# A change to a kernel

A Trainium2 kernel in Tile. Each change is traced through the code before it is run; then its result is given, and at the end why.

## The reference

~~~python
import math
import jax, jax.numpy as jnp
from jax import lax
import numpy as np
D_MODEL = 1024
BATCH = 1
SEQ = 2048
DEPTH = 1
GRID_W = 64
ROPE_THETA = 10000.0
Q_BLOCK = 128
EPS = 1e-6
MLA_HEADS = 8
Q_LORA = 384
KV_LORA = 256
MLA_NOPE = 64
MLA_ROPE = 32
MLA_V = 64
MLA_QK = MLA_NOPE + MLA_ROPE
GQA_HEADS = 8
GQA_KV_HEADS = 2
GQA_HD = 64
IN_SPLITS = (Q_LORA, KV_LORA, MLA_ROPE, GQA_HEADS * GQA_HD, GQA_KV_HEADS * GQA_HD, GQA_KV_HEADS * GQA_HD)
IN_WIDTH = sum(IN_SPLITS)
MLA_OUT = MLA_HEADS * MLA_V
GQA_OUT = GQA_HEADS * GQA_HD
MIX_WIDTH = MLA_OUT + GQA_OUT
D_FF = int(math.ceil((8 * D_MODEL / 3) / 256) * 256)
kernel_name = "hybrid_mla_gqa_axial_encoder_block"
def rmsnorm(x, g):
    xf = x.astype(jnp.float32)
    y = xf * lax.rsqrt(jnp.mean(xf * xf, axis=-1, keepdims=True) + EPS)
    return (y * g.astype(jnp.float32)).astype(x.dtype)
def axial_angles(rows, d_rot):
    d_ax = d_rot // 2
    inv = ROPE_THETA ** (-(jnp.arange(0, d_ax, 2, dtype=jnp.float32) / d_ax))
    row = jnp.repeat(jnp.arange(rows, dtype=jnp.float32), GRID_W)
    col = jnp.tile(jnp.arange(GRID_W, dtype=jnp.float32), rows)
    return row[:, None] * inv[None, :], col[:, None] * inv[None, :]
def rotate(x, ang):
    n = x.shape[-1] // 2
    c = jnp.cos(ang)[:, None, :].astype(x.dtype)
    s = jnp.sin(ang)[:, None, :].astype(x.dtype)
    x1, x2 = x[..., :n], x[..., n:]
    return jnp.concatenate([x1 * c - x2 * s, x1 * s + x2 * c], axis=-1)
def axial_rope(x, ang_r, ang_c):
    d_ax = x.shape[-1] // 2
    return jnp.concatenate([rotate(x[..., :d_ax], ang_r), rotate(x[..., d_ax:], ang_c)], axis=-1)
def blocked_attention(q, k, v, scale):
    B, S, H, D = q.shape
    Hk = k.shape[2]
    G = H // Hk
    Dv = v.shape[-1]
    nb = S // Q_BLOCK
    kf = k.astype(jnp.float32)
    vf = v.astype(jnp.float32)
    qb = q.reshape(B, nb, Q_BLOCK, Hk, G, D).transpose(1, 0, 3, 4, 2, 5)
    def one_block(qblk):
        s = jnp.einsum('bkgqd,bskd->bkgqs', qblk.astype(jnp.float32), kf) * scale
        p = jax.nn.softmax(s, axis=-1)
        return jnp.einsum('bkgqs,bskd->bkgqd', p, vf)
    o = lax.map(one_block, qb)
    o = o.transpose(1, 0, 4, 2, 3, 5).reshape(B, S, H * Dv)
    return o.astype(q.dtype)
def setup_inputs(seed: int = 0) -> dict:
    key = jax.random.key(seed)
    ks = jax.random.split(key, 20)
    L = DEPTH
    def w(k, shape, fan_in):
        return jax.random.normal(k, shape, jnp.float32) * (fan_in ** -0.5)
    def gain(k, n):
        return 1.0 + 0.02 * jax.random.normal(k, (L, n), jnp.float32)
    return {
        "x": jax.random.normal(ks[0], (BATCH, SEQ, D_MODEL), jnp.float32),
        "norm1_g": gain(ks[1], D_MODEL),
        "w_in": w(ks[2], (L, D_MODEL, IN_WIDTH), D_MODEL),
        "q_a_norm_g": gain(ks[3], Q_LORA),
        "w_q_b": w(ks[4], (L, Q_LORA, MLA_HEADS * MLA_QK), Q_LORA),
        "kv_a_norm_g": gain(ks[5], KV_LORA),
        "w_kv_b": w(ks[6], (L, KV_LORA, MLA_HEADS * (MLA_NOPE + MLA_V)), KV_LORA),
        "mla_q_norm_g": gain(ks[7], MLA_QK),
        "mla_k_norm_g": gain(ks[8], MLA_QK),
        "gqa_q_norm_g": gain(ks[9], GQA_HD),
        "gqa_k_norm_g": gain(ks[10], GQA_HD),
        "mla_out_norm_g": gain(ks[11], MLA_OUT),
        "gqa_out_norm_g": gain(ks[12], GQA_OUT),
        "w_o": w(ks[13], (L, MIX_WIDTH, D_MODEL), MIX_WIDTH),
        "norm2_g": gain(ks[14], D_MODEL),
        "w_gate": w(ks[15], (L, D_MODEL, D_FF), D_MODEL),
        "w_up": w(ks[16], (L, D_MODEL, D_FF), D_MODEL),
        "w_down": w(ks[17], (L, D_FF, D_MODEL), D_FF),
    }
def reference(x, norm1_g, w_in, q_a_norm_g, w_q_b, kv_a_norm_g, w_kv_b,
              mla_q_norm_g, mla_k_norm_g, gqa_q_norm_g, gqa_k_norm_g,
              mla_out_norm_g, gqa_out_norm_g, w_o, norm2_g, w_gate, w_up, w_down):
    B, S, _ = x.shape
    rows = S // GRID_W
    ang_r_mla, ang_c_mla = axial_angles(rows, MLA_ROPE)
    ang_r_gqa, ang_c_gqa = axial_angles(rows, GQA_HD)
    offsets = list(np.cumsum(IN_SPLITS)[:-1])
    for l in range(DEPTH):
        h = rmsnorm(x, norm1_g[l])
        p = h @ w_in[l]
        cq, ckv, kpe, gq, gk, gv = jnp.split(p, offsets, axis=-1)
        cq = rmsnorm(cq, q_a_norm_g[l])
        q_a = (cq @ w_q_b[l]).reshape(B, S, MLA_HEADS, MLA_QK)
        ckv = rmsnorm(ckv, kv_a_norm_g[l])
        kv = (ckv @ w_kv_b[l]).reshape(B, S, MLA_HEADS, MLA_NOPE + MLA_V)
        k_nope, v_a = kv[..., :MLA_NOPE], kv[..., MLA_NOPE:]
        k_pe = jnp.broadcast_to(kpe[:, :, None, :], (B, S, MLA_HEADS, MLA_ROPE))
        k_a = jnp.concatenate([k_nope, k_pe], axis=-1)
        q_a = rmsnorm(q_a, mla_q_norm_g[l])
        k_a = rmsnorm(k_a, mla_k_norm_g[l])
        q_a = jnp.concatenate([q_a[..., :MLA_NOPE], axial_rope(q_a[..., MLA_NOPE:], ang_r_mla, ang_c_mla)], axis=-1)
        k_a = jnp.concatenate([k_a[..., :MLA_NOPE], axial_rope(k_a[..., MLA_NOPE:], ang_r_mla, ang_c_mla)], axis=-1)
        o_a = blocked_attention(q_a, k_a, v_a, MLA_QK ** -0.5)
        q_b = rmsnorm(gq.reshape(B, S, GQA_HEADS, GQA_HD), gqa_q_norm_g[l])
        k_b = rmsnorm(gk.reshape(B, S, GQA_KV_HEADS, GQA_HD), gqa_k_norm_g[l])
        v_b = gv.reshape(B, S, GQA_KV_HEADS, GQA_HD)
        q_b = axial_rope(q_b, ang_r_gqa, ang_c_gqa)
        k_b = axial_rope(k_b, ang_r_gqa, ang_c_gqa)
        o_b = blocked_attention(q_b, k_b, v_b, GQA_HD ** -0.5)
        mixed = jnp.concatenate([rmsnorm(o_a, mla_out_norm_g[l]), rmsnorm(o_b, gqa_out_norm_g[l])], axis=-1)
        x = x + mixed @ w_o[l]
        h2 = rmsnorm(x, norm2_g[l])
        x = x + (jax.nn.silu(h2 @ w_gate[l]) * (h2 @ w_up[l])) @ w_down[l]
    return x
_drawn_inputs = setup_inputs
def setup_inputs(seed=0):
    import zlib
    import numpy as np
    out = dict(_drawn_inputs(seed))
    spreads = {}
    factors = {'q_a_norm_g': 5.767,
     'kv_a_norm_g': 2.945,
     'mla_q_norm_g': 5.577,
     'mla_k_norm_g': 4.836,
     'gqa_q_norm_g': 4.744,
     'gqa_k_norm_g': 4.756,
     'mla_out_norm_g': 5.149,
     'gqa_out_norm_g': 5.424,
     'norm2_g': 5.124}
    for name, (base, spread) in spreads.items():
        noise = np.random.default_rng([zlib.crc32(name.encode()), seed]).standard_normal(out[name].shape)
        drawn = base * np.exp(spread * noise) if base else spread * noise
        out[name] = __import__('jax').numpy.asarray(drawn.astype(out[name].dtype))
    for name, factor in factors.items():
        out[name] = (out[name] * factor).astype(out[name].dtype)
    return out
~~~

## The kernel

This version passes the check below. Parts that the changes do not touch are left out, as marked.

~~~python
import math
from contextlib import ExitStack
import numpy as np
import concourse.bass as bass
import concourse.tile as tile
from concourse import mybir
from concourse.masks import make_identity
from concourse._compat import with_exitstack
F32 = mybir.dt.float32
F32R = mybir.dt.float32r
BF16 = mybir.dt.bfloat16
AF = mybir.ActivationFunctionType
# ... lines 13 to 16 left out
P = 128
S = 2048
NT = S // P
D = 1024
KD = D // P
QL, KVL, ROPE, NOPE, QK, VD = 384, 256, 32, 64, 96, 64
H = 8
HD = 64
GKV = 2
FF = 2816
NF = FF // P
NP = NF // 2
EPS = 1e-6
GRID_W = 64
TAB = 2 * HD + 2 * ROPE
VW = 130
CH = 512
NCH = S // CH
# ... lines 35 to 44 left out
):
# ... lines 46 to 50 left out
    dram = ctx.enter_context(tc.tile_pool(name="dram", bufs=1, space=DRAM))
    const = ctx.enter_context(tc.tile_pool(name="const", bufs=1))
    d_qh = dram.tile([H, QK, S], F32, name="d_qh")
    d_ql = dram.tile([H, QK, S], F32, name="d_ql")
    d_kh = dram.tile([H, QK, S], F32, name="d_kh")
    d_kl = dram.tile([H, QK, S], F32, name="d_kl")
# ... lines 57 to 60 left out
    d_v = dram.tile([H + GKV, P, NT, VW], F32, name="d_v")
    d_one = dram.tile([1, S], F32, name="d_one")
    d_x1 = dram.tile([NT, P, D], F32, name="d_x1")
    d_h = dram.tile([NCH, P, KD, CH], F32, name="d_h")
    d_s = dram.tile([2, 7, P, KD // 2, CH], F32, name="d_s")
    d_a = dram.tile([2, 7, NP, P, CH], F32, name="d_a")
    d_w = dram.tile([7, NP, P, CH], F32, name="d_w")
    ident = const.tile([P, P], F32, name="ident")
    make_identity(nc, ident)
    uid = [0]
    pools = {}
    BANKS = {"sc": 4, "mx": 2, "px": 1, "py": 1}
    TURN = ["sc", "mx", "px", "sc", "sc", "mx", "sc", "py"]
    turn = [0]
    def pst(tag=None):
        uid[0] += 1
        if "a" in pools:
            return pools["a"].tile([P, CH], F32, tag="pa", name=f"pa_{uid[0]}")
        if tag is None:
            tag = TURN[turn[0] % len(TURN)]
            turn[0] += 1
        return pools["b"].tile([P, CH], F32, tag=tag, name=f"{tag}_{uid[0]}", bufs=BANKS[tag])
    def store(dst, src):
        nc.sync.dma_start(dst, src.bitcast(F32))
    def fetch(dst, src):
        nc.sync.dma_start(dst.bitcast(F32), src)
    NG = 23
    C_QA, C_KVA, C_MO, C_GO, C_N2, C_Q, C_K, C_IN = 0, 3, 5, 9, 13, 21, 22, 23
    gcol = const.tile([P, NG + KD], F32, name="gcol")
# ... lines 90 to 95 left out
    def load_gains():
# ... lines 97 to 99 left out
        nc.sync.dma_start(grow[C_Q:C_Q + 1, 0:NOPE], mla_q_norm_g[:, 0:NOPE])
        nc.sync.dma_start(grow[C_K:C_K + 1, 0:NOPE], mla_k_norm_g[:, 0:NOPE])
# ... lines 102 to 104 left out
    def rstd_of(dst, v):
        uid[0] += 1
        t = small.tile([P, 16], F32, tag="rt", name=f"rt_{uid[0]}")[:, 0:dst.shape[-1]]
        nc.scalar.activation(out=t, in_=v, func=AF.Sqrt)
        nc.vector.reciprocal(dst, t)
        nc.vector.tensor_tensor(out=v, in0=v, in1=dst, op=ALU.mult)
        nc.vector.scalar_tensor_tensor(out=t, in0=v, scalar=-0.5, in1=dst, op0=ALU.mult, op1=ALU.mult)
        nc.vector.scalar_tensor_tensor(out=dst, in0=t, scalar=1.5, in1=dst, op0=ALU.add, op1=ALU.mult)
    def rstd(dst, src, mul, add):
        uid[0] += 1
        v = small.tile([P, 16], F32, tag="rv", name=f"rv_{uid[0]}")[:, 0:dst.shape[-1]]
        nc.vector.tensor_scalar(out=v, in0=src, scalar1=mul, scalar2=add, op0=ALU.mult, op1=ALU.add)
        rstd_of(dst, v)
    def split_w(hi, lo, raw, col):
        nc.scalar.activation(out=hi, in_=raw, func=AF.Copy, scale=gcol[:, col:col + 1])
        nc.vector.scalar_tensor_tensor(out=lo, in0=raw, scalar=gcol[:, col:col + 1], in1=hi,
                                       op0=ALU.mult, op1=ALU.subtract)
    def mm3(dst, ah, al, bh, bl, first, last):
        nc.tensor.matmul(dst, ah, bh, start=first, stop=False)
        nc.tensor.matmul(dst, ah, bl, start=False, stop=False)
        nc.tensor.matmul(dst, al, bh, start=False, stop=last)
    def transpose_split(hi, lo, src, n):
        for b0 in range(0, n, 4):
            m = min(4, n - b0)
            tp = pst()
            for j in range(m):
                nc.tensor.transpose(tp[:, j * P:(j + 1) * P], src[:, (b0 + j) * P:(b0 + j + 1) * P], ident)
            hv = hi[:, b0:b0 + m, :].rearrange("p a b -> p (a b)")
            lv = lo[:, b0:b0 + m, :].rearrange("p a b -> p (a b)")
            nc.scalar.copy(hv, tp[:, 0:m * P])
            nc.vector.tensor_tensor(out=lv, in0=tp[:, 0:m * P], in1=hv, op=ALU.subtract)
# ... lines 136 to 143 left out
    a1 = a_rest.enter_context(tc.tile_pool(name="a1", bufs=1, side="right"))
    a2 = a_rest.enter_context(tc.tile_pool(name="a2", bufs=2, side="right"))
    pools["a"] = a_ps.enter_context(tc.tile_pool(name="pa", bufs=8, space=PSUM))
    def gain_cols(src, c, n):
        gps = pst()
        nc.tensor.transpose(gps[:, 0:n], src, ident[:n, :n])
        nc.vector.tensor_copy(gcol[:, c:c + n], gps[:, 0:n])
# ... lines 151 to 156 left out
    wkl = [aw.tile([P, H * P], F32R, name=f"wkl{k}") for k in range(2)]
    STB = 3
    slots = [("stg", a2, 2)] * 2 + [("st", a1, STB)] * STB
    slot = [0]
    def load_w(w, k, c0, hi, lo, col):
        tag, pool, bufs = slots[slot[0] % len(slots)]
        slot[0] += 1
        n = hi.shape[-1]
        raw = pool.tile([P, n], F32, tag=tag, name=f"raw_{col}_{k}_{c0}", bufs=bufs)
# ... lines 166 to 171 stand in the diff
        nc.sync.dma_start(xt, x[t * P:(t + 1) * P, :])
    def a_tab(t):
        d = st[t]
        d["tab"] = tab = a2.tile([P, TAB], F32, tag="tab", name=f"tab_{t}", bufs=3)
        nc.sync.dma_start(tab, rope_tab[t * P:(t + 1) * P, :])
    def a_t1(t, part):
        d = st[t]
        if part == 0:
            d["ss"] = ss = a2.tile([P, 4], F32, tag="ss", name=f"ss_{t}", bufs=3)
            junk = a1.tile([P, D], F32, tag="junk", name=f"jx_{t}")
            nc.scalar.activation(out=junk, in_=d["x"], func=AF.Square, accum_out=ss[:, 0:1])
            d["xh"] = a1.tile([P, KD, P], F32R, tag="xh", name=f"xh_{t}", bufs=2)
            d["xl"] = a1.tile([P, KD, P], F32R, tag="xl", name=f"xl_{t}", bufs=2)
        ks = slice(4 * part, 4 * part + 4)
# ... lines 186 to 188 left out
    def a_p(ts, chunks):
        for t in ts:
            for nm, c0, n in chunks:
                st[t][nm] = pst()
# ... lines 193 to 195 left out
        for k, t, (nm, c0, n) in todo:
            d = st[t]
# ... lines 198 to 200 left out
            if k < KD - 1 or nm not in ("pc", "pk"):
                continue
            ss, pt = d["ss"], d[nm]
            junk = a1.tile([P, D], F32, tag="junk", name=f"j{nm}_{t}")
# ... lines 205 to 211 left out
            for b0, b1, m, c in sums:
                nc.scalar.activation(out=junk[:, b0:b1], in_=pt[:, b0:b1], func=AF.Square, scale=m ** -0.5,
                                     accum_out=ss[:, c:c + 1])
    def a_scal1(t):
        d = st[t]
        d["r"] = r = a2.tile([P, 8], F32, tag="r", name=f"r_{t}", bufs=3)
        rstd(r[:, 0:1], d["ss"][:, 0:1], 1.0 / D, EPS)
        nc.vector.tensor_tensor(out=r[:, 1:2], in0=r[:, 0:1], in1=r[:, 0:1], op=ALU.mult)
        tab = d["tab"]
        for nm, g in (("tq", ggq), ("tk", ggk)):
            d[nm] = tg = a2.tile([P, 2 * HD], F32, tag=nm, name=f"{nm}_{t}")
            nc.gpsimd.tensor_tensor(out=tg[:, 0:HD], in0=tab[:, 0:HD], in1=g, op=ALU.mult)
# ... lines 224 to 226 left out
            for f in range(2):
                nc.gpsimd.tensor_tensor(out=tv[:, :, f, :], in0=sv[:, :, f, :], in1=gv[:, :, 1 - f, :], op=ALU.mult)
    def a_scal2(t):
        d = st[t]
        ss, r = d["ss"], d["r"]
        rstd(r[:, 5:7], ss[:, 1:3], r[:, 1:2], EPS)
        nc.vector.tensor_scalar(out=r[:, 4:5], in0=ss[:, 3:4], scalar1=r[:, 1:2], scalar2=EPS,
                                op0=ALU.mult, op1=ALU.add)
        nc.vector.tensor_scalar(out=r[:, 5:7], in0=r[:, 5:7], scalar1=r[:, 0:1], scalar2=None,
                                op0=ALU.mult)
        d["r2"] = r2 = a2.tile([P, 2], F32, tag="r2", name=f"r2_{t}", bufs=3)
        nc.vector.tensor_tensor(out=r2, in0=r[:, 5:7], in1=r[:, 5:7], op=ALU.mult)
    def rope(dst, src, cc, sn, nh, dim, nm, eng=None):
        eng = eng or nc.gpsimd
        t1 = a1.tile([P, H, HD], F32, tag="t1", name=f"t1_{nm}")
        t2 = a1.tile([P, H, HD], F32, tag="t2", name=f"t2_{nm}")
        n = dim // 4
        shp = [P, nh, dim]
        eng.tensor_tensor(out=t1[:, 0:nh, 0:dim], in0=src, in1=_bc(cc, 1, shp), op=ALU.mult)
        sv = src.rearrange("p h (a f n) -> p h a f n", a=2, f=2)
        tv = t2[:, 0:nh, 0:dim].rearrange("p h (a f n) -> p h a f n", a=2, f=2)
        nv = sn.rearrange("p (a f n) -> p a f n", a=2, f=2)
        for f in range(2):
            nc.gpsimd.tensor_tensor(out=tv[:, :, :, f, :], in0=sv[:, :, :, 1 - f, :],
                                    in1=_bc(nv[:, :, f, :], 1, [P, nh, 2, n]), op=ALU.mult)
        eng.tensor_tensor(out=dst, in0=t1[:, 0:nh, 0:dim], in1=t2[:, 0:nh, 0:dim], op=ALU.add)
    def head_sums(dst, src, nh, dim, nm, n):
        junk = a1.tile([P, D], F32, tag="junk", name=f"jh_{nm}")
        jv = junk[:, 0:nh * dim].rearrange("p (h d) -> p h d", d=dim)
        nc.scalar.activation(out=jv, in_=src, func=AF.Square, scale=n ** -0.5)
        nc.vector.tensor_reduce(out=dst, in_=jv, axis=AX.X, op=ALU.add)
    def scaled(dst, src, r, hs, nh, dim):
        nc.vector.scalar_tensor_tensor(out=dst, in0=src, scalar=r, in1=_bc(hs, 2, [P, nh, dim]),
                                       op0=ALU.mult, op1=ALU.mult)
    def a_gqa(t):
        d = st[t]
        r = d["r"]
        d["gqo"] = gqo = a1.tile([P, H, HD], F32, tag="gqo", name=f"gqo_{t}", bufs=2)
        d["gko"] = gko = a1.tile([P, GKV, HD], F32, tag="gko", name=f"gko_{t}", bufs=2)
# ... lines 266 to 275 left out
    def a_gv(t):
        d = st[t]
        r = d["r"]
        d["vst"] = vst = a2.tile([P, H + GKV, VW], F32R, tag="stg", name=f"vst_{t}")
        nc.gpsimd.memset(vst[:, :, P:VW].bitcast(F32), 1.0)
        gv = d["pv"][:, P:2 * P].rearrange("p (h d) -> p h d", d=VD)
        nc.scalar.activation(out=vst[:, H:, VD:P], in_=gv, func=AF.Copy, scale=r[:, 0:1])
        nc.vector.scalar_tensor_tensor(out=vst[:, H:, 0:VD], in0=gv, scalar=r[:, 0:1],
                                       in1=vst[:, H:, VD:P], op0=ALU.mult, op1=ALU.subtract)
    def a_t3(t):
        d = st[t]
        d["ch"] = a1.tile([P, 5, P], F32R, tag="ch", name=f"ch_{t}")
        d["cl"] = a1.tile([P, 5, P], F32R, tag="cl", name=f"cl_{t}")
        transpose_split(d["ch"], d["cl"], d["craw"], 5)
    def a_q(t):
# ... lines 291 to 297 stand in the diff
        nc.gpsimd.tensor_tensor(out=kp[:, 0, :], in0=kp[:, 0, :], in1=r[:, 0:1].to_broadcast([P, ROPE]), op=ALU.mult)
        rope(kp, kp, cc, sn, 1, ROPE, f"kp{t}")
        nh = H // 2
        qv = []
        for j in range(2):
            pt = pst()
            for k in range(3):
                mm3(pt[:, 0:nh * QK], d["ch"][:, k, :], d["cl"][:, k, :],
                    wqh[k][:, j * nh * QK:(j + 1) * nh * QK], wql[k][:, j * nh * QK:(j + 1) * nh * QK],
                    k == 0, k == 2)
            qv.append(pt[:, 0:nh * QK].rearrange("p (h d) -> p h d", d=QK))
            head_sums(hs[:, j * nh:(j + 1) * nh], qv[j], nh, QK, f"q{t}_{j}", QK)
        rstd(hs, hs, r2[:, 0:1], EPS)
        for j in range(2):
            hsl = slice(j * nh, (j + 1) * nh)
            scaled(qo[:, hsl, :], qv[j], r[:, 5:6], hs[:, hsl], nh, QK)
        nc.gpsimd.tensor_tensor(out=qo[:, :, NOPE:QK], in0=qo[:, :, NOPE:QK],
                                in1=_bc(grq, 1, [P, H, ROPE]), op=ALU.mult)
        rope(qo[:, :, NOPE:QK], qo[:, :, NOPE:QK], cc, sn, H, ROPE, f"q{t}")
# ... lines 317 to 323 stand in the diff
        for j in range(2):
            pt = pst()
            for k in range(2):
                mm3(pt, d["ch"][:, 3 + k, :], d["cl"][:, 3 + k, :],
                    wkh[k][:, j * CH:(j + 1) * CH], wkl[k][:, j * CH:(j + 1) * CH], k == 0, k == 1)
            kv.append(pt.rearrange("p (h d) -> p h d", d=P))
            head_sums(hs[:, j * nh:(j + 1) * nh], kv[j][:, :, 0:NOPE], nh, NOPE, f"k{t}_{j}", QK)
        rstd(hs, hs, r2[:, 1:2], r[:, 4:5])
        for j in range(2):
            hsl = slice(j * nh, (j + 1) * nh)
            kn, vv = kv[j][:, :, 0:NOPE], kv[j][:, :, NOPE:P]
            scaled(ko[:, hsl, 0:NOPE], kn, r[:, 6:7], hs[:, hsl], nh, NOPE)
            nc.scalar.activation(out=vst[:, hsl, VD:P], in_=vv, func=AF.Copy, scale=r[:, 6:7])
            nc.vector.scalar_tensor_tensor(out=vst[:, hsl, 0:VD], in0=vv, scalar=r[:, 6:7],
                                           in1=vst[:, hsl, VD:P], op0=ALU.mult, op1=ALU.subtract)
        nc.gpsimd.tensor_tensor(out=ko[:, :, NOPE:QK], in0=kp.to_broadcast([P, H, ROPE]),
                                in1=_bc(hs, 2, [P, H, ROPE]), op=ALU.mult)
        if t < NT - 1:
# ... lines 342 to 372 stand in the diff
        hi = a1.tile([P, 5, P], F32R, tag="gst0", name=f"gsh_{t}")
        lo = a1.tile([P, 5, P], F32R, tag="gst1", name=f"gsl_{t}")
        tp = pst()
        gq = d["gqo"].rearrange("p h d -> p (h d)")
        for j in range(4):
            nc.tensor.transpose(tp[:, j * P:(j + 1) * P], gq[:, j * P:(j + 1) * P], ident)
        nc.scalar.copy(hi[:, 0:4, :].rearrange("p a b -> p (a b)"), tp)
        nc.vector.tensor_tensor(out=lo[:, 0:4, :].rearrange("p a b -> p (a b)"), in0=tp,
                                in1=hi[:, 0:4, :].rearrange("p a b -> p (a b)"), op=ALU.subtract)
        tk = pst()
        nc.tensor.transpose(tk[:, 0:P], d["gko"].rearrange("p h d -> p (h d)"), ident)
        nc.scalar.copy(hi[:, 4, :], tk[:, 0:P])
        nc.vector.tensor_tensor(out=lo[:, 4, :], in0=tk[:, 0:P], in1=hi[:, 4, :], op=ALU.subtract)
        for tl, dq, dk in ((hi, d_gqh, d_gkh), (lo, d_gql, d_gkl)):
            for e in range(2):
                store(dq[e::2, :, tok].rearrange("h p s -> p h s"), tl[e * HD:(e + 1) * HD, 0:4, :])
                store(dk[e, :, tok], tl[e * HD:(e + 1) * HD, 4, :])
    def a_next(t):
        if t < NT:
            a_load(t)
            a_tab(t)
    def load_in(ks, cut):
        c0, hi, lo = cut
        for k in ks:
            load_w(w_in, k, c0, hi[k], lo[k], C_IN + k)
# ... lines 398 to 416 left out
    one = a1.tile([1, D], F32, tag="junk", name="one")
# ... lines 418 to 444 left out
    a_q(0)
    a_t1(3, 1)
    a_scal1(3)
    a_kv(0)
    a_gv(2)
    a_p((2,), P_MLA[:1])
    a_t3(1)
    a_t4g(2)
    a_t4m(0, "q")
    a_p((2,), P_MLA[1:])
    a_scal2(2)
# ... lines 456 to 462 stand in the diff
        a_t3(t - 1)
        a_t4m(t - 2, "k" if t > 3 else "qk")
        a_p((t,), P_GQA[1:])
        a_gqa(t)
        a_gv(t)
        a_t1(t + 1, 0)
        if t == LAST - 1:
            break
        a_q(t - 1)
        a_t1(t + 1, 1)
        a_scal1(t + 1)
        a_kv(t - 1)
        a_p((t,), P_MLA[:1])
        a_t4g(t)
        a_p((t,), P_MLA[1:])
        a_scal2(t)
        a_t4m(t - 1, "q")
    a_t1(LAST, 1)
    a_scal1(LAST)
    a_p((LAST,), P_GQA)
    a_in.close()
    c_stack, b_stack = ExitStack(), ExitStack()
    op = c_stack.enter_context(tc.tile_pool(name="op", reuse_waits="tile", bufs=2))
    bs = b_stack.enter_context(tc.tile_pool(name="bs", reuse_waits="tile", bufs=2))
    UN = NT // 2
    QHB, QLB = 3, 2
# ... lines 489 to 494 stand in the diff
        py=7.45, X=0.6, Y=0.75, Z=0.7, T=3.6, D=1.49,
        dx=[0.0, -0.5, -0.5, -0.5, -0.3, 0.0, -0.3, -0.6, -0.6, -0.35, -0.35, -0.35, -0.35, 0.4, 0.4, -0.1],
        dy=[0.6, 0.55, 0.35, 0.35, 0.35, 0.35, 0.35, 0.35, 0.35, 0.35, 0.1, 0.1, 0.1, 0.1, 0.1, 0.1],
        sums=[3, 4])
    MLA = dict(
        S=-1.75, E=-0.05, C=0.7, B=1.4, Cq=0.8, Bp=1.4, A=1.35, M=-4.1, R=0.5, Sh=1.6, Sc=1.2, px=5.9,
        py=7.35, X=1.0, Y=1.1, Z=0.75, T=3.85, D=2.1,
        dx=[0.0, -0.5, -0.5, -0.5, -1.0, 0.5, -0.2, -0.65, -0.85, -1.15, -1.15, -1.15, -1.15, -1.15, -0.65, -1.15],
        dy=[0.1, -0.15, -0.15, -0.15, -0.15, -0.15, -0.15, -0.35, -0.4, -0.4, -0.65, -0.45, -0.65, 0.05, -0.65, -0.65],
        sums=[])
    ORDER = list(range(H, 2 * H)) + list(range(H))
# ... lines 506 to 512 stand in the diff
        todo = []
        if h < H:
            hd["kh"] = kh = op.tile([QK + 1, S], F32R, tag="op0", name=f"kh_{h}")
            hd["kl"] = kl = op.tile([QK, S], F32R, tag="op1", name=f"kl_{h}")
            todo += [(kh[0:QK, :], d_kh[h]), (kl, d_kl[h])]
            one = kh[QK:QK + 1, :]
            vi = h
        else:
            g = h - H
            vi = H + g // (H // GKV)
            one = None
            if vi in shared:
                hd["kk"], hd["k1"], hd["v"] = shared[vi]
            else:
                hd["kk"] = kk = op.tile([P, S], F32R, tag="op0", name=f"kk_{h}")
                hd["k1"] = k1 = op.tile([HD + 1, S], F32R, tag="op1", name=f"k1_{h}")
                e = vi - H
                todo += [(kk[0:HD, :], d_gkh[e]), (kk[HD:P, :], d_gkl[e]), (k1[0:HD, :], d_gkh[e])]
                one = k1[HD:HD + 1, :]
        if n == 0:
            cut = S - 2 * P
            for dst, src in todo:
                fetch(dst[:, 0:cut], src[:, 0:cut])
            late.extend((dst[:, cut:S], src[:, cut:S]) for dst, src in todo)
        else:
            for dst, src in todo:
                fetch(dst, src)
        if one is not None:
# ... lines 541 to 547 stand in the diff
                shared[vi] = hd["kk"], hd["k1"], v
    qs = {}
    def load_q(u, lo):
        n, c = divmod(u, NCH)
        h = ORDER[n]
        cs = slice(c * CH, (c + 1) * CH)
        if lo:
            ql = bs.tile([QK, CH], F32R, tag="ql", name=f"ql_{u}", bufs=QLB)
            qs[u, 1] = ql
            if h < H:
                fetch(ql, d_ql[h, :, cs])
            else:
                fetch(ql[0:HD, :], d_gql[h - H, :, cs])
        else:
            qh = bs.tile([P, CH], F32R, tag="qh", name=f"qh_{u}", bufs=QHB)
            qs[u, 0] = qh
            if h < H:
                fetch(qh[0:QK, :], d_qh[h, :, cs])
            else:
                fetch(qh[0:HD, :], d_gqh[h - H, :, cs])
                fetch(qh[HD:P, :], d_gqh[h - H, :, cs])
# ... lines 569 to 577 left out
    def block(m):
        u, r = divmod(m, NT)
        return (u, r % 4, r // 4) if u == 0 else (u, r // 4, r % 4)
    def max_mm(m):
        u, qt, kc = block(m)
        hd = heads[u // NCH]
        if m % NT == 0:
# ... lines 585 to 587 left out
        qt_ = slice(qt * P, (qt + 1) * P)
        ks = slice(kc * CH, (kc + 1) * CH)
        pms[m] = pm = pst("mx")
# ... lines 591 to 594 left out
    def max_reduce(m):
        u, qt, kc = block(m)
        cm, cx = cms[u]
        nc.vector.tensor_reduce(out=cm[:, qt, kc:kc + 1], in_=pms.pop(m), axis=AX.X, op=ALU.max)
        if kc == 3:
            nc.vector.tensor_reduce(out=cx[:, qt:qt + 1], in_=cm[:, qt, :], axis=AX.X, op=ALU.max)
    def shift_mm(u):
        pcs[u] = pc = pst("mx")
        nc.tensor.transpose(pc[0:4, 0:P], cms.pop(u)[1], ident)
    def shift_row(u):
        cr = bs.tile([4, P], F32R, tag="cr", name=f"cr_{u}")
        nc.scalar.activation(out=cr, in_=pcs.pop(u)[0:4, 0:P], func=AF.Copy, scale=-1.0)
        dst = qs[u, 0][QK:QK + 1, :] if mla(u) else qs[u, 1][HD:HD + 1, :]
        nc.scalar.dma_start(dst.bitcast(F32).rearrange("o (a b) -> o a b", a=4), cr.bitcast(F32))
    def score(g):
        u, kt = divmod(g, NT)
        hd = heads[u // NCH]
        qh, ql = qs[u, 0], qs[u, 1]
        ks = slice(kt * P, (kt + 1) * P)
        scs[g] = ps = pst("sc")
# ... lines 615 to 621 left out
    def expo(g):
        i, e = divmod(g, 2)
        out = scs[g]
        if row_sum(i):
            if e == 0:
                exs[i] = bw.tile([P, 2, CH], F32, tag="ex", name=f"ex_{i}", bufs=EXB)
            out = exs[i][:, e]
        nc.scalar.activation(out=out, in_=scs.pop(g) if row_sum(i) else out, func=AF.Exp,
                             scale=(QK if mla(g // NT) else HD) ** -0.5)
    def part(tiles, tag, i, bufs):
        if i not in tiles:
            tiles[i] = bw.tile([P, 2, CH], F32R, tag=tag, name=f"{tag}_{i}", bufs=bufs)
# ... lines 634 to 637 left out
    def low(g):
        i, e = divmod(g, 2)
        nc.vector.tensor_tensor(out=part(pls, "pl", i, PLB)[:, e], in0=scs.pop(g), in1=phs[i][:, e],
                                op=ALU.subtract)
    def high_unit(i):
        nc.scalar.copy(part(phs, "ph", i, PHB), exs[i])
    def low_unit(i):
        nc.gpsimd.tensor_tensor(out=part(pls, "pl", i, PLB), in0=exs.pop(i), in1=phs[i], op=ALU.subtract)
    def add(i):
# ... lines 647 to 653 left out
        else:
            acc = bw.tile([P, 2, CH], F32, tag="acc", name=f"acc_{u}")
# ... lines 656 to 660 left out
    def pv_high(g):
        u, kt = divmod(g, NT)
        if kt == 0:
            pxs[u] = pst("px")
        v = heads[u // NCH]["v"]
        nc.tensor.matmul(pxs[u], v[:, kt, 0:P], phs[g // 2][:, g % 2], start=kt == 0, stop=kt == NT - 1)
    def pv_low(g):
        u, kt = divmod(g, NT)
        i, e = divmod(g, 2)
        if kt == 0:
            pys[u] = pst("py")
        v, py = heads[u // NCH]["v"], pys[u][0:VD + 1, :]
        if row_sum(i):
            nc.tensor.matmul(py, tail1, phs[i][:, e], start=False, stop=False)
        nc.tensor.matmul(py, v[:, kt, VD:P + 1], pls[i][:, e], start=kt == 0, stop=kt == NT - 1)
        if e == 1:
            phs.pop(i)
            pls.pop(i)
    def out_copy(u):
        nc.scalar.copy(xs_[u % 2][0:VD, :], pxs[u][VD:P, :])
    def out_x(u):
        xs = xs_[u % 2]
        nc.vector.tensor_tensor(out=xs[0:VD, :], in0=pxs.pop(u)[0:VD, :], in1=xs[0:VD, :], op=ALU.add)
    def out_y(u):
        o65s[u] = o65 = bw.tile([VD + 1, CH], F32, tag="o65", name=f"o65_{u}")
        nc.vector.tensor_tensor(out=o65, in0=pys.pop(u)[0:VD + 1, :], in1=xs_[u % 2], op=ALU.add)
    def out_mm(u):
        o65 = o65s.pop(u)
        acc = accs.pop(u)[0]
        pts[u] = pt = pst("mx")
        pv = pt.rearrange("p (a b) -> p a b", b=P)
        for j in range(4):
            js = slice(j * P, (j + 1) * P)
            nc.tensor.transpose(pv[:, j, 0:VD + 1], o65[:, js], ident[0:VD + 1, 0:VD + 1])
            nc.tensor.matmul(pv[:, j, VD + 2:VD + 3], acc[:, 0, js], ones, start=True, stop=True)
    def out_div(u):
        n, c = divmod(u, NCH)
        col = heads[n]["col"]
        pv = pts.pop(u).rearrange("p (a b) -> p a b", b=P)
# ... lines 700 to 703 left out
        nc.vector.tensor_tensor(out=o_sb[c][:, :, col:col + VD], in0=pv[:, :, 0:VD],
                                in1=rd.to_broadcast([P, 4, VD]), op=ALU.mult)
    wo = []
    raws = {}
    def load_wo(k):
        raws[k] = raw = (bw if k < 4 else cw).tile([P, D], F32, tag="ex" if k < 4 else "raw", name=f"wr_{k}",
                                                   bufs=EXB if k < 4 else 2)
        nc.sync.dma_start(raw, w_o[k * P:(k + 1) * P, :])
    def split_wo(k):
        wt = (op if k < 4 else gp).tile([P, 2, D], F32R, tag=f"op{k % 2}", name=f"wo_{k}")
        wo.append(wt)
        split_w(wt[:, 0], wt[:, 1], raws.pop(k), C_MO + k)
    cst = {}
    def c_mix(t):
        d = cst[t] = {}
        ms = op.tile([P, 2, KD, P], F32R, tag="opv", name=f"ms_{t}")
        d["mh"], d["ml"] = ms[:, 0], ms[:, 1]
        transpose_split(d["mh"], d["ml"], o_sb[t // 4][:, t % 4, :], KD)
# ... lines 722 to 727 stand in the diff
    a_gqa(LAST)
    a_q(LAST - 2)
    a_kv(LAST - 2)
    a_p((LAST - 1,), P_MLA[:1])
    a_t4g(LAST - 1)
    a_p((LAST - 1,), P_MLA[1:])
    a_scal2(LAST - 1)
    a_t4m(LAST - 2, "q")
    for m in range(4):
        max_block(m)
    a_t3(LAST - 1)
    a_p((LAST,), P_MLA[:1])
    a_t4g(LAST)
    a_gv(LAST)
    store(d_v[H:, :, LAST, :].rearrange("h p c -> p h c"), st[LAST]["vst"][:, H:])
    for dst, src in late:
        fetch(dst, src)
    for m in range(4, 8):
        max_block(m)
    a_t4m(LAST - 2, "k")
    a_p((LAST,), P_MLA[1:])
    a_scal2(LAST)
    a_q(LAST - 1)
    for m in range(8, 12):
        max_block(m)
    a_kv(LAST - 1)
    a_t3(LAST)
    for m in range(12, NT):
# ... lines 756 to 775 stand in the diff
    b0 = b_stack.enter_context(tc.tile_pool(name="b0", reuse_waits="tile", bufs=1))
    bw = b_stack.enter_context(tc.tile_pool(name="bw", reuse_waits="tile", bufs=2))
    ones = b0.tile([P, 1], F32, name="ones")
    nc.gpsimd.memset(ones, 1.0)
    tail1 = b0.tile([P, VD + 1], F32R, name="tail1")
    nc.gpsimd.memset(tail1[:, 0:VD].bitcast(F32), 0.0)
    nc.gpsimd.memset(tail1[:, VD:VD + 1].bitcast(F32), 1.0)
    xs_ = [b0.tile([VD + 1, CH], F32, name=f"xs{i}") for i in range(2)]
    for xs in xs_:
        nc.gpsimd.memset(xs[VD:VD + 1, :], 0.0)
    ops, latest = [], {}
    def at(key, fn, *args):
        key = max(key, latest.get(fn, key))
        latest[fn] = key
        ops.append((key, len(ops), fn, args))
        return key
    for g in range(TOTAL):
        u, kt = divmod(g, NT)
        i, q = g // 2, pace(u)
        at(g + q["S"], score, g)
        at(g + q["E"], expo, g)
        if not row_sum(i):
            at(g + q["C"], high, g)
            at(g + q["B"], low, g)
            if g % 2 == 1:
                at(g + q["A"], add, i)
        elif g % 2 == 1:
            at(g + q["Cq"], high_unit, i)
            at(g + q["Bp"], low_unit, i)
        kx = at(g + q["px"] + q["dx"][kt], pv_high, g)
        ky = at(g + q["py"] + q["dy"][kt], pv_low, g)
        if kt == NT - 1:
            at(kx + q["X"], out_copy, u)
            k = at(kx + q["Y"], out_x, u)
            k = at(max(k + 0.01, ky + q["Z"]), out_y, u)
            k = at(k + q["T"], out_mm, u)
            at(k + q["D"], out_div, u)
    for m in range(EARLY, TOTAL):
        u = m // NT
        q = pace(u)
        k = m - AHEAD + q["M"]
        at(k, max_mm, m)
        k = at(k + q["R"], max_reduce, m)
        if m % NT == NT - 1:
            k = at(k + q["Sh"], shift_mm, u)
            at(k + q["Sc"], shift_row, u)
    for n in range(1, len(ORDER)):
        at((n - 1) * NCH * NT + HEADAT if n > 1 else -99, load_head, n)
    for u in range(CHUNKS):
        if u >= QHB - 1:
# ... lines 826 to 831 stand in the diff
    ops.sort(key=lambda o: (round(o[0], 4), o[1]))
    engines = mybir.EngineType
    with tc.manual_schedule(engines={engines.PE, engines.Activation, engines.DVE, engines.Pool}):
        for _, _, fn, args in ops:
            fn(*args)
    c_mix(0)
    b_stack.close()
    gp = c_stack.enter_context(tc.tile_pool(name="gp", reuse_waits="tile", bufs=2))
    HK = KD // 2
    LEFT = {1: 0, 2: 1, 4: 3}
    RIGHT = {1: 0, 2: 2, 3: 3}
    LSUM = {5: (2, 3, ALU.add), 6: (-5, 0, ALU.subtract), 7: (0, 2, ALU.subtract), 3: (1, -6, ALU.subtract)}
    RSUM = {5: (1, 0, ALU.subtract), 6: (3, -5, ALU.subtract), 7: (3, 1, ALU.subtract), 4: (2, -6, ALU.subtract)}
# ... lines 845 to 848 left out
    def split(hi, lo, src):
        nc.scalar.copy(hi, src)
        nc.vector.tensor_tensor(out=lo, in0=src, in1=hi, op=ALU.subtract)
    hraw = {}
    def load_h(T):
        for kh in range(2):
            hraw[T, kh] = hr = os_.tile([P, HK, 2, CH], F32, tag="o", name=f"hr_{T}_{kh}")
# ... lines 856 to 858 left out
    def token_sum(T, i, q):
        early[i] = acc = fw.tile([P, CH], F32, tag="ss", name=f"ss_{T}_{i}_{q}")
        block_sum(nc.gpsimd, acc, RSUM[i], lambda blk: hraw[T, blk // 2][:, q, blk % 2, :], early)
        nc.sync.dma_start(d_s[T, i - 1, :, q, :], acc)
    fw = ctx.enter_context(tc.tile_pool(name="fw", reuse_waits="tile", bufs=2, side="right"))
# ... lines 864 to 867 left out
    with tc.tile_pool(name="c1", reuse_waits="tile", bufs=1) as c1:
        gn2 = c1.tile([P, D], F32, name="gn2")
        nc.sync.dma_start(gn2, norm2_g[0].partition_broadcast(P))
        def c_stat(t):
# ... lines 872 to 874 left out
            junk = c1.tile([P, CH], F32, tag="cj", name=f"cj_{t}")
            for g in range(2):
                nc.scalar.activation(out=junk, in_=o[:, g * CH:(g + 1) * CH], func=AF.Square,
                                     accum_out=ss[:, g:g + 1])
            rstd(ss[:, 0:2], ss[:, 0:2], 1.0 / CH, EPS)
            d["x1"] = c1.tile([P, D], F32, tag="x1", name=f"x1_{t}", bufs=2)
            nc.sync.dma_start(d["x1"], x[t * P:(t + 1) * P, :])
        def c_proj(t):
            d = cst[t]
            x1, ss = d["x1"], d["ss"]
            for g in range(2):
                for n in range(2):
                    cs = slice(n * CH, (n + 1) * CH)
                    pt = pst()
# ... lines 889 to 891 left out
                    nc.vector.scalar_tensor_tensor(out=x1[:, cs], in0=pt, scalar=ss[:, g:g + 1], in1=x1[:, cs],
                                                   op0=ALU.mult, op1=ALU.add)
# ... lines 894 to 897 left out
            nc.vector.scalar_tensor_tensor(out=h2, in0=x1, scalar=ss[:, 3:4], in1=gn2,
                                           op0=ALU.mult, op1=ALU.mult)
            d["h2"] = h2
        def c_h2(t):
            d = cst.pop(t)
            hs = fw.tile([P, KD, P], F32, tag="hs", name=f"hs_{t}", bufs=1)
            for b0 in (0, 4):
                tp = pst()
                for j in range(4):
                    nc.tensor.transpose(tp[:, j * P:(j + 1) * P], d["h2"][:, (b0 + j) * P:(b0 + j + 1) * P], ident)
                nc.scalar.copy(hs[:, b0:b0 + 4, :].rearrange("p a b -> p (a b)"), tp)
            b, o = divmod(t * P, CH)
            nc.sync.dma_start(d_h[b, :, :, o:o + P], hs)
        c_stat(0)
        for t in range(NT):
            if t + 1 < NT:
# ... lines 914 to 918 left out
            if t == NT // 2:
                load_h(0)
            elif t > NT // 2 and t - NT // 2 - 1 < HK:
                for i in (5, 6, 4, 7):
                    token_sum(0, i, t - NT // 2 - 1)
    c_stack.close()
    cp = ctx.enter_context(tc.tile_pool(name="cp", reuse_waits="tile", bufs=11, side="right"))
    with tc.tile_pool(name="gu", reuse_waits="tile", bufs=1) as gu:
        bop, raws, cs = {}, {}, {}
        def tokens_operand(T, i):
            if T == 0:
                if i in (4, 3):
                    b = os_.tile([P, 2, HK, CH], F32R, tag="o", name=f"b{i}")
                    bop[i] = b[:, 0], b[:, 1]
                else:
                    bop[i] = tuple(gu.tile([P, HK, CH], F32R, name=f"b{i}{e}") for e in "hl")
            hi, lo = bop[i]
            st_ = os_.tile([P, HK, CH], F32, tag="o", name=f"hs_{T}_{i}")
# ... lines 937 to 941 left out
            for q in range(HK):
                split(hi[:, q, :], lo[:, q, :], st_[:, q, :])
        def load_gu(j, nm, T):
            w = w_gate if nm == "g" else w_up
            raws[nm] = raw = fw.tile([P, 2, KD, P], F32, tag="raw", name=f"r{nm}_{T}_{j}")
            for fh in range(2):
                f = j + fh * NP
                nc.sync.dma_start(raw[:, fh], w[:, f * P:(f + 1) * P].rearrange("(k p) c -> p k c", p=P))
        sums, banks = {}, {}
        def product(T, j, nm, i):
            raw = raws[nm]
            def block(blk):
                return raw[:, blk // 2, (blk % 2) * HK:(blk % 2 + 1) * HK, :]
            eng = nc.gpsimd if nm == "g" else nc.vector
            ah = fw.tile([P, HK, P], F32R, tag="ah", name=f"ah_{nm}{T}_{j}_{i}", bufs=5)
            al = fw.tile([P, HK, P], F32R, tag="al", name=f"al_{nm}{T}_{j}_{i}", bufs=5)
            if i in LEFT:
                src = block(LEFT[i])
            else:
                prev = {k: sums.get((nm, k)) for k in (5, 6)}
                if i == 3:
                    src = prev[6]
                else:
                    src = fw.tile([P, HK, P], F32, tag="as", name=f"as_{nm}{T}_{j}_{i}", bufs=4)
                sums[nm, i] = src
                made = block_sum(eng, src, LSUM[i], block, prev)
                if nm == "g":
                    sums["made"] = made
            split(ah, al, src)
            banks[nm, i] = pt = pst()
# ... lines 972 to 974 left out
            def c(n):
                if (nm, n) not in cs:
                    cs[nm, n] = cp.tile([P, CH], F32, tag="c", name=f"c{nm}_{T}_{j}_{n}")
# ... lines 978 to 988 left out
            elif i == 2:
                add("u", "u", 2)
                cs[nm, 0] = cs.pop((nm, "u"))
            elif i == 4:
                add("v", "v", 4)
                cs[nm, 2] = cs.pop((nm, "v"))
# ... lines 995 to 997 left out
        def finish(T, j):
            act = {}
            for blk in (0, 3, 2, 1):
                g, u = cs.pop(("g", blk)), cs.pop(("u", blk))
                nc.scalar.activation(out=g, in_=g, func=AF.Silu)
                nc.vector.tensor_tensor(out=g, in0=g, in1=u, op=ALU.mult)
                act[(0, 2, 1, 3)[blk]] = g
            done = {}
            for i in (1, 4, 2, 5, 7, 6, 3):
                if i in LEFT:
                    acc = act[LEFT[i]]
                else:
                    done[i] = acc = cp.tile([P, CH], F32, tag="c", name=f"ga_{T}_{j}_{i}")
# ... lines 1011 to 1013 left out
        def load_wv(k):
            wvs[k] = wv = os_.tile([P, 4, CH], F32, tag="o", name=f"wv_{k}")
# ... lines 1016 to 1018 left out
        def down_sum(k, i):
            early[i] = acc = fw.tile([P, CH], F32, tag="ss", name=f"ws_{k}_{i}")
# ... lines 1021 to 1024 left out
        for half, ks in zip(asides, (range(HALF), range(HALF, NP))):
            half.append((load_wv, ks[0]))
# ... lines 1027 to 1030 left out
        for T in range(2):
            aside = asides[T]
            every, nth = (NP - 2) * 14 // len(aside), 0
            for j in range(NP):
                first, last = j == 0, j == NP - 1
# ... lines 1036 to 1058 left out
    with tc.tile_pool(name="dg", reuse_waits="tile", bufs=6) as dg:
# ... lines 1060 to 1062 left out
        def load_step(n):
# ... lines 1064 to 1067 left out
            else:
                fh, dh = divmod(RIGHT[i], 2)
# ... lines 1070 to 1076 left out
        for T in range(2):
# ... lines 1078 to 1084 left out
            def add(blk, acc, last):
                th, dh = divmod(blk, 2)
# ... lines 1087 to 1092 left out
            for i in D_ORDER:
                acc = [pst() for _ in range(4)]
                for k in range(NP):
# ... lines 1096 to 1099 left out
                    for e, raw in zip("wt", raws.pop(n)):
                        hi = dg.tile([P, CH], F32R, tag=f"{e}h", name=f"{e}h_{T}_{i}_{k}")
                        lo = dg.tile([P, CH], F32R, tag=f"{e}l", name=f"{e}l_{T}_{i}_{k}")
# ... lines 1103 to 1129 left out
def _rope_table():
    def angles(d_rot):
# ... lines 1132 to 1135 left out
        col = np.tile(np.arange(GRID_W, dtype=np.float32), rows)
# ... lines 1137 to 1149 left out
def kernel(**inputs):
# ... lines 1151 to 1155 left out
    for name, a in feeds:
        arrays[f"in_{name}_dram"] = a
        args.append(nc.dram_tensor(f"in_{name}_dram", a.shape, mybir.dt.from_np(a.dtype), kind="ExternalInput").ap())
    for i, (shape, dtype) in enumerate(_OUTS):
        dt = mybir.dt.from_np(np.dtype(dtype))
        args.append(nc.dram_tensor(f"out_{i}_dram", shape, dt, kind="ExternalOutput").ap())
# ... lines 1162 to 1165 left out
~~~

## The check

Each version is built for the chip and then run in the instruction-level simulator with its race detector on. The run must end, and the outputs must be finite and agree with the reference within bounds. A version can fail by a data race, a semaphore race, a deadlock, NaN or inf, wrong values, a read of memory that it has not written, or a refusal by the build. The simulator fills memory that was never written with NaN and refuses most reads of bytes that still belong to an earlier tile. Tile gives a tile its slot at its first write; tiles of one tag take their slots in the order in which the code first writes them, while other ready work may be reordered; a deadlock over slots is found when the kernel is built.

## Change 1, to the kernel above

~~~diff
--- before.py
+++ after.py
@@ -166,6 +166,7 @@
         nc.sync.dma_start(raw, w[k * P:(k + 1) * P, c0:c0 + n])
         split_w(hi, lo, raw, col)
     st = {}
+    LAST = NT - 1
     def a_load(t):
         d = st[t] = {}
         d["x"] = xt = a2.tile([P, D], F32, tag="x", name=f"x_{t}")
@@ -291,7 +292,9 @@
         d = st[t]
         tab, r, r2 = d["tab"], d["r"], d["r2"]
         cc, sn = tab[:, 2 * HD:2 * HD + ROPE], tab[:, 2 * HD + ROPE:TAB]
-        d["qo"] = qo = a1.tile([P, H, QK], F32, tag="qo", name=f"qo_{t}")
+        if "qo" not in d:
+            d["qo"] = a1.tile([P, H, QK], F32, tag="qo", name=f"qo_{t}")
+        qo = d["qo"]
         hs = a2.tile([P, H], F32, tag="hq", name=f"hq_{t}")
         d["kp"] = kp = a2.tile([P, 1, ROPE], F32, tag="kp", name=f"kp_{t}")
         nc.gpsimd.tensor_tensor(out=kp[:, 0, :], in0=d["craw"][:, 640:672], in1=grk, op=ALU.mult)
@@ -317,7 +320,9 @@
     def a_kv(t):
         d = st[t]
         r, r2, vst, kp = d["r"], d["r2"], d["vst"], d["kp"]
-        d["ko"] = ko = a1.tile([P, H, QK], F32, tag="ko", name=f"ko_{t}")
+        if "ko" not in d:
+            d["ko"] = a1.tile([P, H, QK], F32, tag="ko", name=f"ko_{t}")
+        ko = d["ko"]
         hs = a2.tile([P, H], F32, tag="hk", name=f"hk_{t}")
         nh = H // 2
         kv = []
@@ -342,31 +347,35 @@
             store(d_v[:, :, t, :].rearrange("h p c -> p h c"), vst)
         else:
             store(d_v[0:H, :, t, :].rearrange("h p c -> p h c"), vst[:, 0:H])
+    T4 = {"q": ("qo", C_Q, d_qh, d_ql), "k": ("ko", C_K, d_kh, d_kl)}
+    def t4_block(t, nm, b0, hi, lo, bank=None):
+        src, col = st[t][T4[nm][0]], T4[nm][1]
+        g = gcol[0:QK, col:col + 1]
+        tp = pst(bank)
+        for j in range(4):
+            nc.tensor.transpose(tp[0:QK, j * P:(j + 1) * P], src[:, b0 + j, :], ident)
+        hv = hi[:, b0:b0 + 4, :].rearrange("p a b -> p (a b)")
+        lv = lo[:, b0:b0 + 4, :].rearrange("p a b -> p (a b)")
+        nc.scalar.activation(out=hv, in_=tp[0:QK, :], func=AF.Copy, scale=g)
+        if t != LAST - 1:
+            nc.vector.scalar_tensor_tensor(out=lv, in0=tp[0:QK, :], scalar=g, in1=hv,
+                                           op0=ALU.mult, op1=ALU.subtract)
+        else:
+            raw = a1.tile([P, CH], F32, tag="t1", name=f"t1_{nm}{t}_{b0}")[0:QK, :]
+            nc.scalar.activation(out=raw, in_=tp[0:QK, :], func=AF.Copy, scale=g)
+            nc.gpsimd.tensor_tensor(out=lv, in0=raw, in1=hv, op=ALU.subtract)
+    def t4_store(t, nm, hi, lo):
+        tok = slice(t * P, (t + 1) * P)
+        _, _, dh, dl = T4[nm]
+        store(dh[:, :, tok].rearrange("h p s -> p h s"), hi)
+        store(dl[:, :, tok].rearrange("h p s -> p h s"), lo)
     def a_t4m(t, which="qk"):
-        d = st.pop(t) if which[-1] == "k" else st[t]
-        tok = slice(t * P, (t + 1) * P)
-        for nm, src, col, dh, dl in (("q", d["qo"], C_Q, d_qh, d_ql), ("k", d["ko"], C_K, d_kh, d_kl)):
-            if nm not in which:
-                continue
+        for nm in which:
             hi = a1.tile([QK, H, P], F32R, tag="st", name=f"{nm}sh_{t}", bufs=STB)
             lo = a1.tile([QK, H, P], F32R, tag="st", name=f"{nm}sl_{t}", bufs=STB)
-            g = gcol[0:QK, col:col + 1]
             for b0 in range(0, H, 4):
-                tp = pst()
-                for j in range(4):
-                    nc.tensor.transpose(tp[0:QK, j * P:(j + 1) * P], src[:, b0 + j, :], ident)
-                hv = hi[:, b0:b0 + 4, :].rearrange("p a b -> p (a b)")
-                lv = lo[:, b0:b0 + 4, :].rearrange("p a b -> p (a b)")
-                nc.scalar.activation(out=hv, in_=tp[0:QK, :], func=AF.Copy, scale=g)
-                if t < NT - 2:
-                    nc.vector.scalar_tensor_tensor(out=lv, in0=tp[0:QK, :], scalar=g, in1=hv,
-                                                   op0=ALU.mult, op1=ALU.subtract)
-                else:
-                    raw = a1.tile([P, CH], F32, tag="t1", name=f"t1_{nm}{t}_{b0}")[0:QK, :]
-                    nc.scalar.activation(out=raw, in_=tp[0:QK, :], func=AF.Copy, scale=g)
-                    nc.gpsimd.tensor_tensor(out=lv, in0=raw, in1=hv, op=ALU.subtract)
-            store(dh[:, :, tok].rearrange("h p s -> p h s"), hi)
-            store(dl[:, :, tok].rearrange("h p s -> p h s"), lo)
+                t4_block(t, nm, b0, hi, lo)
+            t4_store(t, nm, hi, lo)
     def a_t4g(t):
         d = st[t]
         tok = slice(t * P, (t + 1) * P)
@@ -456,7 +465,6 @@
     a_t4m(0, "k")
     a_q(1)
     a_kv(1)
-    LAST = NT - 1
     for t in range(3, LAST):
         a_next(t + 1)
         a_p((t,), P_GQA[:1])
@@ -489,6 +497,7 @@
     EXB, PHB, PLB = 3, 5, 6
     AHEAD = 24
     EARLY = 24
+    LATE = 17.5
     HEADAT = 12
     GQA = dict(
         S=-1.6, E=-0.05, C=0.6, B=1.2, Cq=0.85, Bp=1.9, A=1.4, M=1.7, R=0.65, Sh=1.6, Sc=1.9, px=5.45,
@@ -506,7 +515,7 @@
     CHUNKS = len(ORDER) * NCH
     TOTAL = CHUNKS * NT
     WOAT = (TOTAL - 60, TOTAL - 40, TOTAL + 2, TOTAL + 4)
-    heads, shared, late, late_v = {}, {}, [], []
+    heads, shared, late = {}, {}, []
     def load_head(n):
         h = ORDER[n]
         hd = heads[n] = {"mla": h < H, "col": h * VD}
@@ -541,7 +550,9 @@
             fetch(one, d_one)
             hd["v"] = v = op.tile([P, NT, VW], F32R, tag="opv", name=f"v_{h}")
             if n == 0:
-                late_v.append((v, d_v[vi]))
+                cut = LAST - 1
+                fetch(v[:, 0:cut], d_v[vi][:, 0:cut])
+                late.append((v[:, cut:], d_v[vi][:, cut:]))
             else:
                 fetch(v, d_v[vi])
             if h >= H:
@@ -722,6 +733,12 @@
     def max_block(m):
         max_mm(m)
         max_reduce(m)
+    qk = op.tile([P, 2, H, QK], F32, tag="opv", name="qk_last")
+    st[LAST]["qo"], st[LAST]["ko"] = qk[:, 0], qk[:, 1]
+    last = {}
+    for e, nm in enumerate("qk"):
+        qk = op.tile([QK, 2, H, P], F32R, tag=f"op{e}", name=f"{nm}_last")
+        last[nm] = qk[:, 0], qk[:, 1]
     load_head(0)
     for u in range(QHB - 1):
         load_q(u, 0)
@@ -756,20 +773,17 @@
         max_block(m)
     for u in range(QLB - 1):
         load_q(u, 1)
+    a_q(LAST)
     shift_mm(0)
     shift_row(0)
-    a_q(LAST)
     a_t4m(LAST - 1, "q")
     a_kv(LAST)
     a_t4m(LAST - 1, "k")
-    for dst, src in late_v:
-        fetch(dst, src)
     for m in range(NT, EARLY):
         max_block(m)
     a_ps.close()
     del pools["a"]
     pools["b"] = ctx.enter_context(tc.tile_pool(name="pb", reuse_waits="tile", bufs=1, space=PSUM))
-    a_t4m(LAST)
     a_rest.close()
     os_ = ctx.enter_context(tc.tile_pool(name="os", reuse_waits="tile", bufs=4, side="right"))
     o_sb = [os_.tile([P, 4, D], F32, tag="o", name=f"o_{c}") for c in range(NCH)]
@@ -826,6 +840,10 @@
             at(NT * (u - QHB + 1) + 1.2, load_q, u, 0)
         if u >= QLB - 1:
             at(NT * (u - QLB + 1) + 1.2, load_q, u, 1)
+    for e, nm in enumerate("qk"):
+        for b0 in (0, 4):
+            k = at(LATE + 6 * e + b0 / 2, t4_block, LAST, nm, b0, *last[nm], "mx")
+        at(k + 0.01, t4_store, LAST, nm, *last[nm])
     for k in range(4):
         at(WOAT[k], load_wo, k)
         at(WOAT[k] + 8, split_wo, k)
~~~

### Trace

1. The diff, hunk by hunk.
 - `LAST = NT - 1` (15) moves above `a_load`.
 - `a_q` and `a_kv` use a pre-set `d["qo"]` / `d["ko"]` if there is one; otherwise they take tags qo and ko of `a1`.
 - `a_t4m` is cut into `t4_block` (one PSUM bank, four transposes, hi and lo) and `t4_store`. The Pool form of lo now applies only to t = 14, and `st.pop` goes.
 - `LATE = 17.5` is new and `late_v` is removed.
 - `load_head(0)` fetches `v[:, 0:14]` at once and puts `v[:, 14:]` in `late`.
 - `qk_last` (tag opv), `q_last` (op0) and `k_last` (op1) are new tiles of pool `op`.
 - `a_q(LAST)` moves before `shift_mm(0)`. The late_v fetches and `a_t4m(LAST)` are removed.
 - Four `t4_block` and two `t4_store` calls enter the scheduled list, on bank tag "mx".

2. Sizes. The slot of opv is set by `v`: 16*130*4 = 8320 bytes. `qk_last` is 2*8*96*4 = 6144. The slots of op0 and op1 are S*4 = 8192 bytes, and `q_last` is 2*8*128*4 = 8192. No tag grows, so there is no space question here.

3. Can the new `op` tiles deadlock with the heads? Slots are given at first write. In opv the first write is `fetch(v[:, 0:cut], ...)` in `load_head(0)`, then `qk_last` in `a_q(LAST)`: two slots. In op0, `kk_8` comes first and `q_last` second, at key 17.5. Heads at n = 1, 2, 3 have g = 1, 2, 3, so g // 4 = 0, vi = 8, and they come from `shared`. The next real load is n = 4 at key 3*64 + 12 = 204. `t4_store` for k is at about 17.5 + 6 + 2 + 0.01 = 25.51. Both staging tiles and `qk_last` have had their last readers long before 204. This closes on those keys.

4. Does the moved transpose use anything freed by `a_rest.close()`? For t = 15, `t != LAST - 1` is true, so the Vector form runs and reads `tp`, `g` and `hv`. `gcol` and `ident` are in `const`, the source is in `op`, and hi and lo are in `op`. No `a1` tile is touched. Operands: ScalarE reads PSUM and writes SBUF; VectorE has one PSUM tensor input and one SBUF input. The Trainium skill's PSUM page allows at most one PSUM tensor input for VectorE, and that is kept.

5. Is PSUM turnover on "mx" safe? There are two mx banks. Each `max_mm` is followed by `max_reduce` 0.65 keys later (q["R"] for GQA). A `t4_block` emits its four transposes and both its readers in one call, so the bank is released by instructions already in the list. Keys 17.5, 19.5, 23.5 and 25.5 are rising, so `latest` does not alter them. No cycle shows.

6. For t = 14, `a_t4m` still takes the Pool form: `raw` is in SBUF under tag t1, 512 floats in a slot of 8*64 = 512 floats. GpSimd reads SBUF only. The loop `for nm in which` with "qk" gives q then k, as the old tuple did. Dropping `st.pop(t)` only keeps a Python dict, and nothing printed tests for absence.

7. Are the MLA q/k stores for token tile 15 done before they are read? MLA heads have n of 8 or more; `load_head(8)` is at 7*64 + 12 = 460, after key 25.5. `d_qh` for the first MLA chunk is fetched at about 16*(32 - 2), also later. This closes on program order.

8. Now the moved read of `d_v`. Before, `fetch(v, d_v[8])` ran after `a_kv(LAST)`. Which bytes does it need, and who writes them? For t < 15 the only printed store is in `a_kv(t)`: `store(d_v[:, :, t, :]...)`, which covers all ten heads. `a_gv` fills `vst[:, H:]` in SBUF but issues no store. For t = 15, heads 8 and 9 are stored by the explicit `store(d_v[H:, :, LAST, :]...)`.

9. Which `a_kv` calls come before `load_head(0)`? The first printed ones are `a_kv(0)` and `a_kv(1)`. The loop `for t in range(3, LAST)` calls `a_kv(t - 1)`: t = 3 gives 2, t = 8 gives 7, t = 13 gives 12. At t = 14 the test `if t == LAST - 1: break` leaves before `a_q(t - 1)`, so `a_kv(13)` is not called in the loop. After `load_head(0)` come `a_gqa(LAST)`, `a_q(LAST - 2)` and `a_kv(LAST - 2)`, the last being `a_kv(13)`.

10. The new line is `fetch(v[:, 0:cut], d_v[vi][:, 0:cut])` with cut = LAST - 1 = 14, so it reads token tiles 0 to 13 of `d_v[8]`. Tiles 0 to 12 have been stored. Tile 13 has no write ahead of this read; its store stands later in the program. Tracked dependencies order that later store behind the read, which keeps the read on unwritten bytes.

11. Is the cut right for the other tensors, as a comparison? Keys use `cut = S - 2 * P` = 1792, which is tiles 0 to 13, and `d_gkh` tile 13 is written by `a_t4g(13)` in the loop at t = 13. The key cut is sound because `a_t4g(t)` runs one tile ahead of `a_kv(t)`. V tiles lag by one, so the same cut does not suit them.

12. The late part: `late.append((v[:, cut:], d_v[vi][:, cut:]))` covers tiles 14 and 15. The `for dst, src in late` loop stands after the explicit store of tile 15, but before `a_kv(LAST - 1)`, which follows `for m in range(8, 12)`. Tile 14 is therefore also read before its only printed store. That is a second instance of the same fault.

13. Could a left-out line store these tiles? Lines 398 to 444 stand before `a_q(0)` or amid the opening tiles, when tile 13 has not even been loaded. `a_gv`, `a_kv` and `a_t4g`, as printed, hold the stores. The tail from `load_head(0)` to `a_kv(LAST)` is printed through the diff and shows none for 13 ahead of the fetch.

14. Would it be a race instead? Tile records DRAM tile accesses and orders the later store behind the earlier read, so an unordered pair is not what shows. The unwritten bytes are NaN-filled. If the copy itself is not refused, `pv_high` at kt = 13 would carry NaN into the output.

15. Forecast. The slot reuse, the mx banks and the late q/k stores hold. The first fault, certain on every schedule, is the DMA reading `d_v[8]` tile 13 before `a_kv(13)` stores it, with tile 14 following in the late fetch. The expected report is a read of never-written memory, with NaN downstream as the alternative face of it.

Verdict before the run: it reads memory that it has not written, or goes out of bounds (chance of passing: 4 in 100).

### Result

The version produced NaN or inf.

~~~text
NonfiniteError: d_v_68 has 16640 nan elements, 7.142857142857142%
~~~

## Trying a fix

Steps 10 and 12 found it. The message's 16640 NaN elements are 128 * 130, one token tile of `d_v[8]`; 7.142857142857142% is 1 of 14. The early fetch must end before tile 13, and the rest must follow `a_kv(LAST - 1)`, which stores tile 14.

~~~diff
--- before.py
+++ after.py
@@ -516,5 +516,5 @@
     TOTAL = CHUNKS * NT
     WOAT = (TOTAL - 60, TOTAL - 40, TOTAL + 2, TOTAL + 4)
-    heads, shared, late = {}, {}, []
+    heads, shared, late, late_v = {}, {}, [], []
     def load_head(n):
         h = ORDER[n]
@@ -551,7 +551,7 @@
             hd["v"] = v = op.tile([P, NT, VW], F32R, tag="opv", name=f"v_{h}")
             if n == 0:
-                cut = LAST - 1
+                cut = LAST - 2
                 fetch(v[:, 0:cut], d_v[vi][:, 0:cut])
-                late.append((v[:, cut:], d_v[vi][:, cut:]))
+                late_v.append((v[:, cut:], d_v[vi][:, cut:]))
             else:
                 fetch(v, d_v[vi])
@@ -769,4 +769,6 @@
         max_block(m)
     a_kv(LAST - 1)
+    for dst, src in late_v:
+        fetch(dst, src)
     a_t3(LAST)
     for m in range(12, NT):
~~~

The early fetch now reads tiles 0 to 12, all stored in the loop. Tiles 13 to 15 are read after `a_kv(13)`, `a_kv(14)` and the explicit store of tile 15. The first write of `v` stays ahead of `qk_last`, so slot order and space are unchanged. What remains is the part of the change that the NaN hid: the run of the scheduled `t4_block` calls. Their keys leave an mx bank free, so a pass is likely. Chance of passing: 87 in 100.

The patched version passed the check.

The pass fits the cure: each part of `v` is now fetched after its stores. No run tested the two moves apart, and the patched version was not run on a chip. It fetches tiles 13 and 15 later than their stores require, since both are stored before the `late` loop: "the rest must follow" holds only for tile 14. "All stored in the loop" is false as well: `a_kv(0)` and `a_kv(1)`, which store tiles 0 and 1, stand before the loop.

## Why change 1 failed

The deciding rule comes from the code: a store that stands after a read cannot supply it. Tracked dependencies hold such a store back until the read is done, so they keep the fault.

The earlier passing kernel was protected by `late_v`, which fetched the whole of `v` after `a_kv(LAST)`. By the code a chip would be harmed too: stale DRAM would serve as V (not run).

The trace in hindsight. The forecast named the right fault, but the verdict expected a report of never-written memory, and the run reported that read as NaN. Steps 9 and 10 decided it.

Step 13 is false in "`a_gv`, `a_kv` and `a_t4g`, as printed, hold the stores": `a_gv` issues none, as step 8 says. The conclusion stands. That step also argued from the position of the left-out lines among 398 to 444.

Step 15 expected "NaN downstream" as the other face of the fault, but the message names `d_v_68`, the tensor being fetched. The path through `pv_high` in step 14 was therefore not tested.

The failing run did not reach step 12's tile 14. The patched version fetches that tile after its store. Its pass also fits the closures on slots and mx banks.

To carry over. When one fetch is split into an early and a late part, list for each tensor which indices are stored before each part; the last one alone is not enough, since at the `late` loop tile 15 of `d_v[8]` was stored and tile 14 was not. A cut that suits the keys need not suit V, whose store lags by one tile.
